# A change to a kernel

A Trainium2 kernel in raw Bass. Each change is traced through the code before it is run; then its result is given, and at the end why.

## The inputs

From the reference program:

~~~python
D_MODEL = 1024
BATCH = 1
SEQ = 512
DEPTH = 1
DEC_BATCH = 8
DEC_SEQ = 8
PAST_LEN = 2048
PAGE_SIZE = 128
N_HEADS = 8
HEAD_DIM = 64
ATT_WIDTH = N_HEADS * HEAD_DIM
IDX_HEADS = 4
IDX_DIM = 64
TOP_K_MAX = 256
Q_BLOCK = 128
ROPE_THETA = 10000.0
POOL_WINDOWS = (2, 4, 8, 16)
POOL_GROUPS = 4
POOL_WIDTH = 512
POOL_GW = POOL_WIDTH // POOL_GROUPS
POOL_STATE = 15
N_EXPERTS = 64
TOP_K_EXPERTS = 8
N_GROUPS = 8
TOPK_GROUPS = 4
EXPERT_DIM = 256
SHARED_DIM = 256
ROUTED_SCALE = 2.5
PLE_DIM = 256
LN_EPS = 1e-5
DN_ALPHA = (2 * DEPTH) ** 0.25
DN_BETA = (8 * DEPTH) ** -0.25
IN_SIZES = (ATT_WIDTH, HEAD_DIM, HEAD_DIM, IDX_HEADS * IDX_DIM, IDX_DIM, IDX_HEADS, POOL_WIDTH, D_MODEL, D_MODEL)
IN_WIDTH = sum(IN_SIZES)
kernel_name = 'dsa_pool_hybrid_moe_step'
~~~

The reference program's inputs, by name, type and shape:

~~~text
x_prompt: float32 [1, 512, 1024]
x_sample: float32 [8, 8, 1024]
cache_k: float32 [1, 160, 128, 64]
cache_v: float32 [1, 160, 128, 64]
cache_kidx: float32 [1, 160, 128, 64]
state_pool: float32 [1, 8, 15, 512]
page_table: int32 [8, 16]
p_prompt: float32 [1, 1, 512, 256]
p_sample: float32 [1, 8, 8, 256]
w_in: float32 [1, 1024, 3524]
w_att_out: float32 [1, 512, 1024]
w_pool_grp: float32 [1, 4, 128, 128]
pool_scale: float32 [1, 512]
w_pool_out: float32 [1, 512, 1024]
w_out: float32 [1, 1024, 1024]
ln1_g: float32 [1, 1024]
ln1_b: float32 [1, 1024]
w_router: float32 [1, 1024, 64]
router_bias: float32 [1, 64]
w_exp13: float32 [1, 64, 1024, 512]
w_exp2: float32 [1, 64, 256, 1024]
w_sh13: float32 [1, 1024, 512]
w_sh2: float32 [1, 256, 1024]
ln2_g: float32 [1, 1024]
ln2_b: float32 [1, 1024]
w_ple_in: float32 [1, 256, 1024]
w_ple_gate: float32 [1, 1024, 1024]
~~~

## The kernel

This version passes the check below. Parts that the changes do not touch are left out, as marked.

~~~python
from contextlib import ExitStack
import concourse.bass as bass
from concourse import mybir
P = 128
D = 1024
KT = D // P
SEQ = 512
DB = 8
DT = 8
NS = DB * DT
NTOK = SEQ + NS
PAST = 2048
# ... lines 13 to 21 left out
NE = 64
# ... lines 23 to 33 left out
BIG = 8192.0
# ... lines 35 to 44 left out
AX = mybir.AxisListType.X
ROWS = [128, 128, 128, 128, 64]
IN_QUADRANT = [1, 3, 0, 2]
IDX_AT = [32 * IN_QUADRANT.index(i) for i in range(4)]
NT = len(ROWS)
# ... lines 50 to 62 left out
def constants():
# ... lines 64 to 82 left out
    put("tbase", np.tile((128.0 * np.arange(5) - BIG)[None, :], (P, 1)))
# ... lines 84 to 97 left out
    put("mine", (owner[:, None, :] == np.arange(2)[None, :, None]).reshape(6, P).T)
    put("quarter", (4 * BIG + p // 32)[:, None])
# ... lines 100 to 104 left out
    cs, sn = np.cos(ang.astype(np.float64)).astype(np.float32), np.sin(ang.astype(np.float64)).astype(np.float32)
    rot = np.zeros((NT * P, 2, HD), np.float32)
    rot[:NTOK, 0] = np.concatenate([cs, cs], 1)
# ... lines 108 to 115 stand in the diff
    def turn_in(t):
        add(("xT", t, 0), "act")
# ... lines 118 to 201 left out
        add(("mT", t, 1), "dve")
    def turn_h(t):
# ... lines 204 to 229 stand in the diff
    NB = 6
    number, bank_of, prev = {}, {}, {}
    count = {"act": 0, "dve": 0}
    last_in = [None] * NB
    for n, (key, who) in enumerate(jobs):
        count[who] += 1
        number[key] = (who, count[who])
# ... lines 237 to 240 left out
    with ctx:
        def sem(name):
            return ctx.enter_context(nc.semaphore(name))
        KB = 1024
# ... lines 245 to 249 left out
        C0, SMALL, RING, GATE = 0, 7 * KB, 14 * KB, 46 * KB
        assert NCONST * 4 <= SMALL
        LG = GATE + 40 * KB
# ... lines 253 to 257 left out
        PV = QT + 18 * KB
        def const(name, rows=P):
            of, w = CONSTS[name]
            return at(C0 + 4 * of, w, rows)
# ... lines 262 to 321 left out
        att = at(GATE + 9216, 512)
        probsT = [at(GATE + 11264 + 2 * KB * s, 512) for s in range(2)]
# ... lines 324 to 331 left out
        mT = [at(GATE + TILE_AT[t], KT * ROWS[t]).rearrange("p (k n) -> p k n", k=KT) for t in range(NT)]
# ... lines 333 to 335 left out
        wrout = at(PV + 28 * KB, KT * NE).rearrange("p (k e) -> p k e", k=KT)
        rbias = at(PV + 30 * KB, NE)
# ... lines 338 to 340 left out
        R0 = PV + 8 * KB
        sS = at(R0, NT * NE).rearrange("p (t e) -> p t e", t=NT)
        selM = at(R0 + 1280, NT * NE).rearrange("p (t e) -> p t e", t=NT)
        sbt = at(R0 + 2560, NE)
        g88 = at(R0 + 2816, NE).rearrange("p (g k) -> p g k", g=8)
        gsum = at(R0 + 3072, 8)
        gtop = at(R0 + 3104, 8)
        grest = at(R0 + 3136, 8)
        gmask = at(R0 + 3328, 8)
        gadd = at(R0 + 3360, 8)
        msk = at(R0 + 3392, NE)
        e8 = at(R0 + 3648, 8)
        repl = at(R0 + 3680, NE)
        ggate = at(R0 + 3936, NE)
# ... lines 355 to 361 stand in the diff
        shaT = [at(SHARED_T_AT[t], 2 * ROWS[t]).rearrange("p (k n) -> p k n", k=2) for t in range(NT)]
        VF = 9
        V8 = at(SMALL, NT * NE * VF // 2).bitcast(BF16).rearrange("p (t e k) -> p t e k", t=NT, e=NE)
        posm = at(RING + 24 * KB + 1280, NT * NE).rearrange("p (t e) -> p t e", t=NT)
# ... lines 366 to 370 left out
        w13 = [at(LG + 16 * KB * s, KT * 512).rearrange("p (k n) -> p k n", k=KT) for s in range(4)]
        w13_rows = [at(LG + 16 * KB * s, KT * 512)for s in range(4)]
# ... lines 373 to 376 left out
        xg_cols = [x.rearrange("p (j k a) -> p k j a", j=4, k=KT) for x in xg]
        hp = xr
        xgT = [at(PV + (16 + 4 * s) * KB, D).rearrange("p (k n) -> p k n", k=KT) for s in range(2)]
        ye = [at(PV + 24 * KB, D), at(GATE + 8 * KB, D)]
        onehot = [at(RING + 24 * KB + 2560 * s, NT * P // 2).bitcast(BF16).rearrange("p (t n) -> p t n", t=NT) for s in range(2)]
        esig = [at(GATE + (12 + s) * KB, ED) for s in range(2)]
        eact = [at(GATE + (14 + s) * KB, ED) for s in range(2)]
        posm2 = at(PV + 29 * KB + 512, NT * NE).rearrange("p (t e) -> p t e", t=NT)
        onehot2 = at(PV + 28 * KB, NT * P // 2).bitcast(BF16).rearrange("p (t n) -> p t n", t=NT)
        eactT = [at(GATE + (16 + s) * KB, 2 * P).rearrange("p (k n) -> p k n", k=2) for s in range(2)]
# ... lines 387 to 390 left out
        longest = at(SMALL + 6560, 8, 1)
        blocks_f = at(SMALL + 6592, 8, 1)
        blocks_i = at(SMALL + 6628, 1, 1).bitcast(I32)
        wo1 = at(LG + 72 * KB, KT * 512).rearrange("p (k n) -> p k n", k=KT)
# ... lines 395 to 408 left out
        ps = [ctx.enter_context(nc.psum_tensor(f"ps{i}", [P, 512], F32)) for i in range(8)]
# ... lines 410 to 455 left out
        step = sem("vector_step")
# ... lines 457 to 472 left out
        att_ready = sem("att_ready")
# ... lines 474 to 481 left out
        routed = sem("routed")
        shsig_ready = sem("shared_sigmoid_ready")
        sh_done = sem("shared_done")
        sha_ready = sem("shared_act_ready")
        part_up = sem("shared_part_up")
        part_taken = sem("shared_part_taken")
        w13_in = [sem(f"up_weights_in{s}") for s in range(4)]
        w2_in = [sem(f"down_weights_in{s}") for s in range(4)]
# ... lines 490 to 499 left out
        ranked = sem("places_in_lists_ready")
# ... lines 501 to 519 left out
        ov_s = sem("further_scattered")
        shifted = sem("further_block_shifted")
# ... lines 522 to 527 stand in the diff
        fifth_in = sem("first_tile_choice_five_in")
        last_in_ = sem("first_tile_last_choices_in")
# ... lines 530 to 549 left out
        def filled(eng, key):
            who, n = number[key]
            eng.wait_ge(bank_filled[who], n)
        def read(eng, key):
            who, n = number[key]
            eng.wait_ge(bank_read[who], n)
        def half(b, t, c):
            return b[64 * c:64 * c + NS] if t == 4 else b[0:ROWS[t]]
        def claim(pe, key):
            order["pe"].append(key)
            if prev[key]:
                read(pe, prev[key])
            return ps[bank_of[key]]
        def take(eng, key):
            order[number[key][0]].append(key)
            filled(eng, key)
            return ps[bank_of[key]]
        def fills(ins, key):
            ins.then_inc(bank_filled[number[key][0]], 1)
        def frees(ins, key):
            ins.then_inc(bank_read[number[key][0]], 1)
# ... lines 571 to 574 left out
        def all_rows_stored(eng):
            eng.wait_ge(rows_stored[0], 16 * 3 * 3)
            eng.wait_ge(rows_stored[1], 16 * 3 * 2)
# ... lines 578 to 589 stand in the diff
        def parts_of(k):
            return [divmod(4 * k + i, PARTS) for i in range(4)]
# ... lines 592 to 594 left out
            return (PARTS * e + PARTS - 1) // 4
        def choice_landed(eng, j):
# ... lines 597 to 603 stand in the diff
                with eng.Fori(0, extra) as blk:
                    if before:
# ... lines 606 to 611 stand in the diff
                page = [eng.value_load(pages[0:1, bass.ds(b * NPG + 4 * g4 + j, 1)], min_val=0, max_val=a["n_phys"] - 1) for j in range(4)]
                for j in range(4):
                    for table, dest in parts:
                        eng.dma_start(dest(4 * g4 + j), a[table][0][bass.ds(page[j], 1)].rearrange("a p d -> p (a d)")).then_inc(done, 16)
        def load_keys(eng, b, done, first, last):
            s = b % KEY_SLOTS
            if b >= KEY_SLOTS:
                filled(eng, ("kT", b - KEY_SLOTS, 3))
            load_pages(eng, b, (("cache_kidx", lambda g: knat[s][:, bass.ds(g, 1), 0:IDX][:, 0, :]),
                                ("cache_k", lambda g: knat[s][:, bass.ds(g, 1), IDX:][:, 0, :])), done[s], first, last)
        def load_values(eng, b):
            if b == 3:
                eng.wait_ge(ust_out, 48)
            if b >= 4:
                filled(eng, ("l", (1, 1, 2, 3)[b - 4], H - 1))
            load_pages(eng, b, (("cache_v", lambda g: values[b][:, bass.ds(g, 1), :][:, 0, :]),), v_in[b])
        block = ctx.enter_context(nc.Block())
        @block.sync
        def _(sp):
# ... lines 631 to 639 left out
            sp.dma_start(ring_view("wq")[:, 0:KT // 2, :], RING_ITEMS[0][1][:, 0:KT // 2, :]).then_inc(wq_begun, 16)
            sp.dma_start(ring_view("wq")[:, KT // 2:, :], RING_ITEMS[0][1][:, KT // 2:, :]).then_inc(ring_in[0], 16)
# ... lines 642 to 671 left out
            def load_13(e, s, done=None):
                sp.dma_start(w13_rows[s], a["w_exp13"][0][bass.ds(e, 1)].rearrange("a (p j) n -> p (a j n)", p=P)).then_inc(done or w13_in[s], 16)
            def load_2(e, s, done=None):
                sp.dma_start(w2_rows[s], a["w_exp2"][0][bass.ds(e, 1)].rearrange("a (p j) n -> p (a j n)", p=P)).then_inc(done or w2_in[s], 16)
            read(sp, ("ost", 3))
            sp.dma_start(wo1, wide("w_out", 8, 512, D)).then_inc(wo1_in, 16)
            for s in range(3):
                load_13(s, s)
# ... lines 680 to 697 stand in the diff
                load_13(4 * g + 4, 0)
                if g > 0:
                    sp.wait_ge(down, 6 * g)
                    load_2(4 * g + 2, 2)
                    load_2(4 * g + 3, 3)
                sp.wait_ge(up, 3 * g + 2)
                load_13(4 * g + 5, 1)
                sp.wait_ge(down, 6 * g + 2)
                load_2(4 * g + 4, 0)
                sp.wait_ge(up, 3 * g + 3)
                load_13(4 * g + 6, 2)
                sp.wait_ge(down, 6 * g + 4)
                load_2(4 * g + 5, 1)
                load_13(4 * g + 7, 3)
            load_four(0)
            for g in range(1, NE // 4 - 1):
# ... lines 714 to 717 left out
            def load_unit(n):
# ... lines 719 to 723 left out
                sp.dma_start(yu[b][0:ROWS[t]], y_dram[j * NTOK + P * t:j * NTOK + P * t + ROWS[t], :]).then_inc(yu_in[b], 16)
            def load_choices(i, j0, j1, done):
# ... lines 726 to 730 left out
                else:
                    for j in range(j0, j1):
                        sp.dma_start(yu[j - EARLY][0:ROWS[t]], y_dram[j * NTOK + P * t:j * NTOK + P * t + ROWS[t], :]).then_inc(done, 16)
            load_unit(0)
            load_unit(1)
            sp.wait_ge(up, last_round(NE - 4) + 1)
            for n in range(2, 5):
                load_unit(n)
            sp.wait_ge(down, 2 * (last_round(NE - 5) + 1))
# ... lines 740 to 742 left out
            sp.wait_ge(up, last_round(NE - 3) + 1)
# ... lines 744 to 774 left out
        def _(pool):
            count = [0]
            def link(ins):
                count[0] += 1
                ins.then_inc(pstep, 1)
                pool.wait_ge(pstep, count[0])
# ... lines 781 to 855 left out
            for i, t in enumerate(MIX_ORDER):
                r = ROWS[t]
                pool.wait_ge(var_ready, i + 1)
                nc.gpsimd.tensor_tensor(rstd[0:r, t:t + 1], mv[0:r, t, 1:2], const("mhalf", r), ALU.pow).then_inc(rstd_ready, 1)
# ... lines 860 to 862 left out
            pool.wait_ge(ranked, 1)
# ... lines 864 to 869 left out
            def gather(e, k):
# ... lines 871 to 873 left out
                pool.sem_inc(passed_pool, 1)
# ... lines 875 to 878 left out
            def scatter(e, k):
                pool.wait_ge(ya, e + 1)
                pool.wait_ge(yb, e + 1)
                pool.sem_inc(passed_pool, 1)
# ... lines 883 to 890 left out
            pool.sem_inc(ov_done, 1)
            def further_rows(n, e):
                pool.wait_ge(ov_v, V_STEPS * n + 4)
                pool.sem_inc(passed_pool, 1)
# ... lines 895 to 899 left out
                pool.sem_inc(passed_pool, 1)
# ... lines 901 to 904 left out
                pool.sem_inc(ov_done, 1)
# ... lines 906 to 918 left out
            def add_gated(i):
                t = LAST_ORDER[i]
                r = ROWS[t]
                for c in range(2):
                    n = 2 * i + c
                    cs = slice(512 * c, 512 * c + 512)
                    pool.wait_ge(mul_done, n + 1)
                    nc.gpsimd.tensor_tensor(m[0:r, t, cs], m[0:r, t, cs], sg[n % 4][0:r, :], ALU.add).then_inc(out_ready, 1)
            for i, t in enumerate(LAST_ORDER):
                r = ROWS[t]
                pool.wait_ge(var2, i + 1)
                nc.gpsimd.tensor_tensor(rstdb[0:r, t:t + 1], mvb[0:r, t, 1:2], const("mhalf", r), ALU.pow).then_inc(rstd2, 1)
# ... lines 931 to 933 left out
        def _(act):
# ... lines 935 to 1097 left out
            def scores(t):
                r = ROWS[t]
                bk = take(act, ("r", t))
                frees(nc.scalar.activation(sS[0:r, t, :], bk[0:r, 0:NE], ACT.Sigmoid), ("r", t))
            def permute(i):
                t = MIX_ORDER[i]
                r = ROWS[t]
                act.wait_ge(h_ready, i + 1)
                for c in range(2):
                    ins = copy(hp[0:r, t, 512 * c:512 * c + 512].rearrange("p (q j a) -> p q j a", q=2, j=8, a=32),
                               m[0:r, t, 512 * c:512 * c + 512].rearrange("p (q a j) -> p q j a", q=2, j=8, a=32))
                ins.then_inc(permuted, 1)
            def shared_sigmoid(t):
                filled(act, ("s13", t))
                nc.scalar.activation(shsig[t][0:ROWS[t], :], ps[bank_of[("s13", t)]][0:ROWS[t], 0:ED], ACT.Sigmoid).then_inc(shsig_ready, 1)
            def shared_turned(t):
                r = ROWS[t]
# ... lines 1115 to 1127 stand in the diff
                    act.wait_ge(scattered[k % 2], 8 * e - 8 * (k % 2))
                copy(ye[k % 2][:, 0:512], ps[2][:, :], scale=meta[:, k, 2:3]).then_inc(ya, 1)
# ... lines 1130 to 1141 left out
            def shared_part(n):
                kind, t, c = SHARED_PARTS[n]
                r = ROWS[t]
                if kind == "s13":
                    act.wait_ge(part_up, n + 1)
                    nc.scalar.activation(shsig[t][0:r, :], ps[4][0:r, 0:ED], ACT.Sigmoid).then_inc(shsig_ready, 1)
                elif kind == "s13T":
                    act.wait_ge(part_up, n + 1)
                    copy(shaT[t], ps[4][:, 0:256].rearrange("p (k n) -> p k n", k=2)[:, :, 0:r]).then_inc(part_taken, 1)
            def further_sigmoid(n, e):
                act.wait_ge(ov_p, P_STEPS * n + 3)
# ... lines 1153 to 1162 stand in the diff
                for k in range(UNROLL):
                    expert(UNROLL * q + k, k)
# ... lines 1165 to 1193 left out
        def _(pe):
            mm = nc.tensor.matmul
# ... lines 1196 to 1371 left out
            def turn_att(t):
                pe.wait_ge(att_ready, t + 1)
# ... lines 1374 to 1377 left out
            for n, (t, h) in enumerate(heads):
# ... lines 1379 to 1386 left out
                if h == 0 and t >= 2:
                    pe.wait_ge(att_ready, t - 1)
# ... lines 1389 to 1392 left out
                if h == H - 1:
                    pe.wait_ge(pv_head, n + 1)
                    pe.sem_inc(pv_done, 1)
# ... lines 1396 to 1405 left out
            for p in range(4):
# ... lines 1407 to 1417 left out
                if p >= 2:
                    pe.wait_ge(att_ready, 4 + p - 1)
# ... lines 1420 to 1429 left out
                pe.wait_ge(att_ready, 4 + p + 1)
# ... lines 1431 to 1434 left out
            for t in range(4):
                for c in range(2):
                    key = ("m1", t, c)
                    b = claim(pe, key)
                    for k in range(4):
                        ins = mm(b[0:ROWS[t], :], attnT[:, k, span(t)], w[:, k, 512 * c:512 * c + 512], start=(k == 0), stop=(k == 3))
                    fills(ins, key)
            b = [claim(pe, ("m1", 4, c)) for c in range(2)]
            ins = two_halves(b, lambda k: attnT[:, k, span(4)], lambda k, c: w[:, k, 512 * c:512 * c + 512], 4)
            for c in range(2):
                fills(ins[c], ("m1", 4, c))
# ... lines 1446 to 1449 left out
            read(pe, ("mT", NT - 1, 0))
            read(pe, ("mT", NT - 1, 1))
            pe.wait_ge(wo1_in, 16)
            w = [weights(pe, "wo0"), wo1]
            def turn_h(i):
                t = MIX_ORDER[i]
                pe.wait_ge(h_ready, i + 1)
                for half_ in range(2):
                    turn4(("hT", t, half_), [m[0:ROWS[t], t, P * k:P * k + P] for k in range(4 * half_, 4 * half_ + 4)], ROWS[t])
            def router(t):
                read(pe, ("hT", t, 1))
                b = claim(pe, ("r", t))
                for k in range(KT):
                    ins = mm(b[0:ROWS[t], 0:NE], hT[t][:, k, :], wrout[:, k, :], start=(k == 0), stop=(k == KT - 1))
                fills(ins, ("r", t))
            for i, t in enumerate(MIX_ORDER):
                if t == 4:
                    b = [claim(pe, ("wo", c, 4)) for c in range(2)]
                    ins = two_halves(b, lambda k: mT[4][:, k, :], lambda k, c: w[c][:, k, :], KT)
                    for c in range(2):
                        fills(ins[c], ("wo", c, 4))
                    pe.wait_ge(ln_in, 64)
                    continue
# ... lines 1473 to 1489 stand in the diff
                pe.wait_ge(sha_ready, AHEAD.index(t) + 1)
# ... lines 1491 to 1516 stand in the diff
                if not (isinstance(i, int) and i < 1):
                    pe.wait_ge(meta_ready, i)
                c = parts_of(k)[0][0]
                for t in range(NT):
                    ins = mm(ps[6][:, 0:2 * VF], onehot[k % 2][:, t, :], V8[:, t, bass.ds(8 * q + c, 2), 0:VF].rearrange("p e k -> p (e k)"), start=(t == 0), stop=(t == NT - 1))
                ins.then_inc(list_ready, 1)
            def regroup_list(e, k, bank=5):
                pe.wait_ge(spread_ready, e + 1)
                if not (isinstance(e, int) and e < 1):
                    pe.wait_ge(pieces_ready, e)
                for i in range(2):
                    ins = mm(ps[bank][:, 0:4], regroup, spread_list[k % 2][:, i, :], start=(i == 0), stop=(i == 1))
                ins.then_inc(regrouped, 1)
            def up_x(q, k):
                i = UNROLL * q + k
                for c in firsts(k):
                    pe.wait_ge(w13_in[c % 4], 32 * q + 16 * (c // 4 + 1))
# ... lines 1534 to 1536 left out
                for kk in range(KT):
                    for n, (c, part) in enumerate(parts_of(k)):
                        w = slice(32 * n, 32 * n + 32)
                        ins = mm(ps[k % 2][w, :], xgT[k % 2][:, kk, w], w13[c % 4][:, kk, :], start=(kk == 0), stop=(kk == KT - 1))
                ins.then_inc(up, 1)
            def down_x(q, k):
                i = UNROLL * q + k
                for c in firsts(k):
                    pe.wait_ge(w2_in[c % 4], 32 * q + 16 * (c // 4 + 1))
# ... lines 1546 to 1549 left out
                for h in range(2):
                    for kk in range(2):
                        for n, (c, part) in enumerate(parts_of(k)):
                            w = slice(32 * n, 32 * n + 32)
                            ins = mm(ps[2 + h][w, :], eactT[k % 2][:, kk, w], w2[c % 4][:, kk, 512 * h:512 * h + 512], start=(kk == 0), stop=(kk == 1))
# ... lines 1555 to 1562 left out
            def expert(q, k, first=False, last=False):
# ... lines 1564 to 1570 left out
                if not (last and k >= UNROLL - 4):
                    make_list(q, k + 4)
                if not (last and k >= UNROLL - 3):
                    regroup_list(i + 3, (k + 3) % UNROLL)
# ... lines 1575 to 1578 left out
            def shared_part(n):
                kind, t, c = SHARED_PARTS[n]
# ... lines 1581 to 1583 left out
                if kind == "s13":
                    w = ring_view("sh13")
# ... lines 1586 to 1592 stand in the diff
                    w = weights(pe, "sh2")
                    ins = two_halves([ps[4], ps[4]], lambda k: shaT[4][:, k, :], lambda k, c: w[:, k, 512 * c:512 * c + 512], 2)[1]
                else:
                    w = weights(pe, "sh2")
                    for k in range(2):
# ... lines 1598 to 1604 stand in the diff
                    r = ROWS[t]
                    ins = mm(ps[6][:, 0:VF], onehot2[0:r, t, :], V8[0:r, t, bass.ds(e, 1), 0:VF][:, 0, :], start=(t == 0), stop=(t == NT - 1))
                ins.then_inc(ov_p, 1)
                pe.wait_ge(ov_v, V_STEPS * n + 3)
                for i in range(2):
                    ins = mm(ps[5][:, 0:4], regroup, spread_list[0][:, i, :], start=(i == 0), stop=(i == 1))
# ... lines 1611 to 1613 left out
                for kk in range(KT):
                    ins = mm(ps[0][:, :], xgT[0][:, kk, :], ov_w13[:, kk, :], start=(kk == 0), stop=(kk == KT - 1))
# ... lines 1616 to 1620 left out
                pe.wait_ge(ov_v, V_STEPS * n + 7)
                for c in range(2):
# ... lines 1623 to 1644 stand in the diff
                for k in range(UNROLL):
                    expert(q, k)
# ... lines 1647 to 1660 left out
            for t in range(4):
                r = ROWS[t]
                for c in range(2):
# ... lines 1664 to 1666 left out
                    for k in range(2):
                        ins = mm(ps[2 + c][0:r, :], peT[:, k, span(t)], wpin[:, k, 512 * c:512 * c + 512], start=(k == 0), stop=(k == 1))
# ... lines 1669 to 1702 left out
        def _(dve):
            v = nc.vector
            steps = [0]
            def link(ins):
                steps[0] += 1
                ins.then_inc(step, 1)
                dve.wait_ge(step, steps[0])
            def mine(key):
                read(dve, key)
# ... lines 1712 to 1763 left out
            for n, (t, h) in enumerate([(t, h) for t in range(1, 4) for h in range(IH)]):
# ... lines 1765 to 1772 left out
                if h == IH - 1:
                    dve.wait_ge(rel_used, n + 1)
                    dve.sem_inc(summed, 1)
            def strike_prompt(rounds):
                base = steps[0]
                per = 6
                with dve.Fori(0, rounds) as i:
                    for t in range(1, 4):
                        dve.wait_ge(step, base + per * i + t - 1)
                        dve.sem_inc(passed_dve, 1)
                        v.max(top8[:, t, :], scoreP[t]).then_inc(step, 1)
                    for t in range(1, 4):
                        dve.wait_ge(step, base + per * i + 2 + t)
                        dve.sem_inc(passed_dve, 1)
# ... lines 1787 to 1822 left out
            def weigh(t):
# ... lines 1824 to 1829 left out
                    v.tensor_tensor(att[:, :].rearrange("p (h d) -> p h d", h=H), ps[6 + t % 2][:, :].rearrange("p (h d) -> p h d", h=H),
                                    erec[:, c8:c8 + 8].unsqueeze(2).broadcast_to([P, H, HD]), ALU.mult).then_inc(att_ready, 1)
# ... lines 1832 to 1846 left out
            dve.sem_inc(mask_s, 1)
# ... lines 1848 to 1859 left out
            for p in range(4):
# ... lines 1861 to 1864 left out
                    frees(v.tensor_copy(probsTS[p % 2][:, 4 * i:4 * i + 4, :], b[:, :].rearrange("p (k n) -> p k n", k=4)), ("ps", p, i))
                b = take(dve, ("ps", p, 4))
                frees(v.tensor_copy(probsTS[p % 2][0:DT, NPG, :], b[0:DT, 0:P]), ("ps", p, 4))
# ... lines 1868 to 1870 left out
                v.tensor_scalar(attS, ps[6 + p % 2][:, 0:HD], erec[:, p:p + 1], None, ALU.mult).then_inc(att_ready, 1)
# ... lines 1872 to 1880 left out
            for n, (t, c) in enumerate([(t, c) for t in range(NT) for c in range(2)]):
# ... lines 1882 to 1884 left out
                cs = slice(512 * c, 512 * c + 512)
                frees(v.tensor_tensor(mtmp[n % 2][0:r, :], half(b, t, c), sga[0:r, t, cs], ALU.mult), key)
                mine(key)
                ins = v.tensor_tensor(m[0:r, t, cs], m[0:r, t, cs], mtmp[n % 2][0:r, :], ALU.add)
# ... lines 1889 to 1909 left out
            def list_fields():
                v.tensor_copy(regroup, const("regroup"))
                link(v.memset(V8[NS:P, NT - 1, :, :].rearrange("p e k -> p (e k)"), 0.0))
                v.tensor_copy(V8[:, :, :, 0:4:3].rearrange("p t e k -> p (t e) k"),
# ... lines 1914 to 1920 stand in the diff
                link(v.tensor_tensor(sbt[0:r, :], sr, rbias[0:r, :], ALU.add))
                for g in range(8):
                    ins = v.max(g88[0:r, g, :], sbt[0:r, 8 * g:8 * g + 8])
                link(ins)
                link(v.tensor_tensor(gsum[0:r, :], g88[0:r, :, 0], g88[0:r, :, 1], ALU.add))
                link(v.max(gtop[0:r, :], gsum[0:r, :]))
                link(v.memset(gtop[0:r, 4:8], BARRED))
                link(v.match_replace(grest[0:r, :], gtop[0:r, :], gsum[0:r, :], -2e30))
                link(v.tensor_scalar(gmask[0:r, :], grest[0:r, :], -1.5e30, None, ALU.is_le))
                link(v.tensor_scalar(gadd[0:r, :], gmask[0:r, :], 1e30, -1e30, ALU.mult, ALU.add))
                mk = msk[0:r, :].rearrange("p (g k) -> p g k", g=8)
                link(v.tensor_tensor(mk, sbt[0:r, :].rearrange("p (g k) -> p g k", g=8), gmask[0:r, :].unsqueeze(2).broadcast_to([r, 8, 8]), ALU.mult))
# ... lines 1933 to 1939 stand in the diff
                link(v.tensor_scalar(ggate[0:r, :], ggate[0:r, :], gden[0:r, 1:2], SCALE_ROUTED, ALU.mult, ALU.mult))
                link(v.tensor_copy(V8[0:r, t, :, 6], ggate[0:r, :]))
                link(v.tensor_tensor(gpart[0:r, :], ggate[0:r, :], V8[0:r, t, :, 6], ALU.subtract))
                link(v.tensor_copy(V8[0:r, t, :, 7], gpart[0:r, :]))
# ... lines 1944 to 1950 stand in the diff
                b = take(dve, key)
                dve.wait_ge(shsig_ready, AHEAD.index(t) + 1)
                link(v.tensor_tensor(shact[t][0:r, :], b[0:r, 0:ED], shsig[t][0:r, :], ALU.mult))
                frees(v.tensor_tensor(shact[t][0:r, :], b[0:r, ED:512], shact[t][0:r, :], ALU.mult), key)
# ... lines 1955 to 1966 stand in the diff
                for c in range(2):
                    key = ("wo", c, t)
                    b = take(dve, key)
# ... lines 1970 to 1997 stand in the diff
            def rows_of(k, n, done, src):
                v.tensor_reduce(meta3[:, k % 2, :], src.rearrange("p (f i) -> p f i", i=3), AX, ALU.add).then_inc(done, 1)
                dve.wait_ge(done, n)
                v.tensor_copy(meta[:, k, 2:3], meta3[:, k % 2, 2:3])
                return v.tensor_scalar(metai[:, k, 0:2], meta3[:, k % 2, 0:2], BIG, None, ALU.add)
            def own_fields(k, n):
                mine = const("mine").rearrange("p (k g) -> p k g", g=2)[:, k % 3, :]
                v.tensor_scalar(fields[:, k % 2, :], ps[6][:, 0:VF], mine[:, 0:1], None, ALU.mult).then_inc(fields_ready, 1)
                dve.wait_ge(fields_ready, 2 * n - 1)
                v.scalar_tensor_tensor(out=fields[:, k % 2, :], in0=ps[6][:, VF:2 * VF], scalar=mine[:, 1:2], in1=fields[:, k % 2, :],
                                       op0=ALU.mult, op1=ALU.add).then_inc(fields_ready, 1)
                dve.wait_ge(fields_ready, 2 * n)
            def spread(k, src):
                return v.tensor_tensor(spread_list[k % 2], src[:, 0:2].unsqueeze(2).broadcast_to([P, 2, 4]),
                                       const("slot_of").unsqueeze(1).broadcast_to([P, 2, 4]), ALU.mult)
            def piece_rows(k, bank=5):
                return v.tensor_scalar(pieces[:, k, :], ps[bank][:, 0:4], 4.0, const("quarter"), ALU.mult, ALU.add)
# ... lines 2015 to 2020 left out
            def one_hot(q, k):
                i = UNROLL * q + k
                if not (isinstance(i, int) and i < 2):
                    dve.wait_ge(list_ready, i - 1)
                parts = parts_of(k)
                for c in sorted({c for c, part in parts}):
                    mine_ = [n for n in range(4) if parts[n][0] == c]
                    lo, n = 32 * mine_[0], 32 * len(mine_)
                    ins = slots_of(8 * q + c, onehot[k % 2][:, :, lo:lo + n], posm, 32 * parts[mine_[0]][1], n)
                ins.then_inc(oh_ready, 1)
# ... lines 2031 to 2052 left out
            def shared_part(n):
                kind, t, c = SHARED_PARTS[n]
                r = ROWS[t]
                if kind == "s13T":
# ... lines 2057 to 2063 stand in the diff
                    dve.sem_inc(sha_ready, 1)
                    return
                for c_ in (range(2) if t == 4 else (c,)):
                    cs = slice(512 * c_, 512 * c_ + 512)
                    ins = v.scalar_tensor_tensor(out=m[0:r, t, cs], in0=m[0:r, t, cs], scalar=ALPHA, in1=half(ps[4], t, c_),
                                                 op0=ALU.mult, op1=ALU.add)
                ins.then_inc(part_taken, 1)
                if n == len(SHARED_PARTS) - 1:
# ... lines 2072 to 2079 stand in the diff
                dve.wait_ge(shifted, blk + 1)
                dve.sem_inc(passed_dve, 1)
            def further_steps(n, e):
                dve.wait_ge(ov_done, n + 1)
# ... lines 2084 to 2101 left out
            link(v.tensor_scalar(posm2, posm, float(P - CAP), None, ALU.add))
            rounds = further(dve, further_steps, next_block)
# ... lines 2104 to 2115 stand in the diff
                i = UNROLL * q + k
                if not (last and k >= UNROLL - 3):
# ... lines 2118 to 2124 left out
                if not (last and k >= UNROLL - 5):
                    one_hot(q, k + 5)
# ... lines 2127 to 2171 left out
            def gated(i):
                t = LAST_ORDER[i]
                r = ROWS[t]
                for c in range(2):
                    n = 2 * i + c
                    cs = slice(512 * c, 512 * c + 512)
                    dve.wait_ge(sg_ready, n + 1)
                    v.tensor_tensor(sg[n % 4][0:r, :], pin[t][0:r, cs], sg[n % 4][0:r, :], ALU.mult).then_inc(mul_done, 1)
                    if i == NT - 1:
                        dve.wait_ge(mul_done, n + 1)
                        v.tensor_tensor(m[0:r, t, cs], m[0:r, t, cs], sg[n % 4][0:r, :], ALU.add).then_inc(last_ready, 1)
# ... lines 2183 to 2220 left out
~~~

## The check

Each version is built for the chip and then run in the instruction-level simulator with its race detector on. The run must end, and the outputs must be finite and agree with the reference within bounds. A version can fail by a data race, a semaphore race, a deadlock, NaN or inf, wrong values, a read of memory that it has not written, or a refusal by the build. The simulator fills memory that was never written with NaN and refuses most reads of bytes that still belong to an earlier tile.

## Change 1, to the kernel above

~~~diff
--- before.py
+++ after.py
@@ -108,8 +108,8 @@
     rot[:NTOK, 1] = np.concatenate([-sn, sn], 1)
     return c, rot
 MIX_ORDER = [4, 0, 1, 2, 3]
-AHEAD = [4, 0, 1, 2]
-LATE_TILE = 3
+AHEAD = [4, 0, 1]
+LATE = [2, 3]
 def plan_banks():
     jobs = []
     add = lambda key, who: jobs.append((key, who))
@@ -204,26 +204,20 @@
         add(("hT", t, 0), "act")
         add(("hT", t, 1), "act")
     for i, t in enumerate(MIX_ORDER):
-        for c in range(2):
-            add(("wo", c, t), "dve")
+        add(("wo", 0, t), "dve")
         if i >= 1:
             turn_h(MIX_ORDER[i - 1])
+        add(("wo", 1, t), "dve")
+        if i >= 1:
             add(("r", MIX_ORDER[i - 1]), "act")
     last = MIX_ORDER[-1]
     add(("s13", AHEAD[0]), "dve")
     turn_h(last)
-    for t in MIX_ORDER[:3]:
-        add(("rank", t), "dve")
     add(("r", last), "act")
     add(("s13", AHEAD[1]), "dve")
-    for t in MIX_ORDER[3:]:
-        add(("rank", t), "dve")
-    add(("count",), "dve")
     add(("s13", AHEAD[2]), "dve")
-    for t in AHEAD[:3]:
+    for t in AHEAD:
         add(("s13T", t), "act")
-    add(("s13", AHEAD[3]), "dve")
-    add(("s13T", AHEAD[3]), "act")
     return jobs
 def build(nc, a, o):
     jobs = plan_banks()
@@ -355,7 +349,7 @@
         gden = at(R0 + 4192, 4)
         incl = at(R0 + 4208, NE)
         gpart = at(R0 + 4464, NE)
-        SHARED_AT = {4: R0 + 8 * KB, 0: R0 + 9 * KB, 1: R0 + 10 * KB, 2: R0 + 11 * KB, 3: GATE + 19 * KB}
+        SHARED_AT = {4: R0 + 8 * KB, 0: R0 + 9 * KB, 1: GATE + 19 * KB, 2: GATE + 19 * KB, 3: GATE + 19 * KB}
         shsig = [at(SHARED_AT[t], ED) for t in range(NT)]
         shact = shsig
         SHARED_T_AT = {4: RING + 28 * KB, 0: RING + 28 * KB + 512, 1: RING + 29 * KB + 512, 2: RING + 30 * KB + 512, 3: GATE + 18 * KB}
@@ -522,6 +516,8 @@
         ov_m = sem("further_meta_summed")
         ov_u = sem("further_silu_done")
         ov_done = sem("further_rounds_done")
+        ov_back = sem("fourth_experts_weights_back")
+        rank_made = sem("ranks_summed")
         yu_in = [sem(f"early_choice_in{b}") for b in range(6)]
         y_added = sem("early_choices_added")
         first_in = sem("first_tile_choices_two_to_four_in")
@@ -578,12 +574,13 @@
         def span(t):
             return slice(P * t, P * t + ROWS[t])
         V_STEPS, P_STEPS = 7, 5
-        SHARED_PARTS = [("s2", 4, 0), ("s2", 0, 0), ("s2", 0, 1), ("s13", LATE_TILE, 0), ("s2", 1, 0), ("s13T", LATE_TILE, 0),
-                        ("s2", 1, 1), ("s2", 2, 0), ("s2", 2, 1), ("s2", 3, 0), ("s2", 3, 1)]
-        PART_EVERY = 3
+        SHARED_PARTS = [("s2", 4, 0), ("s13", 2, 0), ("s2", 0, 0), ("s13T", 2, 0), ("s2", 0, 1), ("s13", 3, 0), ("s2", 1, 0),
+                        ("s13T", 3, 0), ("s2", 1, 1), ("s2", 2, 0), ("s2", 2, 1), ("s2", 3, 0), ("s2", 3, 1)]
+        PART_ROUNDS = [1 + 11 * n // 4 for n in range(len(SHARED_PARTS))]
         def part_of_round(i):
-            n, off = divmod(i - 1, PART_EVERY)
-            return n if off == 0 and 0 <= n < len(SHARED_PARTS) else None
+            return PART_ROUNDS.index(i) if i in PART_ROUNDS else None
+        def late_count(t):
+            return len(AHEAD) + LATE.index(t) + 1
         EARLY_UNITS = [(j, t) for j in range(EARLY) for t in LAST_ORDER]
         UNIT_BUFFER = [n % 6 for n in range(len(EARLY_UNITS))]
         UNIT_USE = [n // 6 + 1 for n in range(len(EARLY_UNITS))]
@@ -597,7 +594,7 @@
             last = last_round(NE - TOPE + j)
             eng.wait_ge(scattered[0], 16 * (last // 2 + 1))
             eng.wait_ge(scattered[1], 16 * ((last + 1) // 2))
-        def further(eng, body, before=None):
+        def further(eng, body, before=None, after=None):
             eng.wait_ge(ov_v, 1)
             extra = eng.value_load(blocks_i[0:1, 0:1], min_val=0, max_val=(NTOK - CAP + P - 1) // P)
             with eng.If(extra > 0):
@@ -606,6 +603,8 @@
                         before(blk)
                     with eng.Fori(0, NE) as e:
                         body(blk * NE + e, e)
+                if after:
+                    after(extra * NE)
             return extra * NE
         def load_pages(eng, b, parts, done, first=0, last=NPG):
             with eng.Fori(first // 4, last // 4) as g4:
@@ -680,18 +679,22 @@
             load_ring("sh13")
             load_ring("sh2")
             read(sp, ("wo", 1, MIX_ORDER[-1]))
-            for s in range(1, 3):
+            for s in range(1, 4):
                 load_2(s, s)
             sp.wait_ge(h_stored, 16 * NT)
             load_2(0, 0)
+            load_13(3, 3)
             def further_weights(n, e):
+                sp.wait_ge(w13_in[3], 16)
+                sp.wait_ge(w2_in[3], 16)
                 sp.wait_ge(ov_done, n + 1)
                 load_13(e, 3, ov_w)
                 load_2(e, 3, ov_w)
-            rounds = further(sp, further_weights)
-            sp.wait_ge(ov_done, rounds + 1)
-            load_13(3, 3)
-            load_2(3, 3)
+            def fourth_back(rounds):
+                sp.wait_ge(ov_done, rounds + 1)
+                load_13(3, 3, ov_back)
+                load_2(3, 3, ov_back)
+            further(sp, further_weights, after=fourth_back)
             gate_w = a["w_ple_gate"][0].rearrange("(k p) n -> p k n", p=P)
             def load_four(g):
                 sp.wait_ge(up, 3 * g + 1)
@@ -1115,13 +1118,11 @@
                 bk = take(act, ("s13T", t))
                 frees(copy(shaT[t], bk[:, 0:256].rearrange("p (k n) -> p k n", k=2)[:, :, 0:r]), ("s13T", t))
             for i, t in enumerate(MIX_ORDER):
-                if i == NT - 1:
-                    shared_sigmoid(AHEAD[0])
                 h_turned(t)
+                permute(i)
                 scores(t)
-                permute(i)
+            shared_sigmoid(AHEAD[0])
             shared_sigmoid(AHEAD[1])
-            shared_sigmoid(AHEAD[2])
             def y_half(e, k):
                 act.wait_ge(down, 2 * e + 1)
                 if not (isinstance(e, int) and e < 2):
@@ -1153,10 +1154,9 @@
                 nc.scalar.activation(esig2, ps[0][:, 0:ED], ACT.Sigmoid).then_inc(ov_a, 1)
             rounds = further(act, further_sigmoid)
             act.wait_ge(ov_done, rounds + 1)
-            for t in AHEAD[:3]:
+            shared_sigmoid(AHEAD[2])
+            for t in AHEAD:
                 shared_turned(t)
-            shared_sigmoid(AHEAD[3])
-            shared_turned(AHEAD[3])
             for k in range(UNROLL):
                 expert(k, k, first=True)
             for q in range(1, ROUNDS // UNROLL - 1):
@@ -1473,17 +1473,18 @@
                 for c in range(2):
                     b = claim(pe, ("wo", c, t))
                     for k in range(KT):
-                        if c == 1 and k == KT // 2:
-                            turn_h(i - 1)
+                        if c == 1 and k == 3:
+                            router(MIX_ORDER[i - 1])
                         ins = mm(b[:, :], mT[t][:, k, :], w[c][:, k, :], start=(k == 0), stop=(k == KT - 1))
                     fills(ins, ("wo", c, t))
-                router(MIX_ORDER[i - 1])
-            def shared_up(t, between=None):
+                    if c == 0:
+                        turn_h(i - 1)
+            def shared_up(t, between):
                 w = weights(pe, "sh13")
                 b = claim(pe, ("s13", t))
                 for k in range(KT):
-                    if k == KT // 2 and between:
-                        between()
+                    if k in between:
+                        between[k]()
                     ins = mm(b[0:ROWS[t], :], hT[t][:, k, :], w[:, k, :], start=(k == 0), stop=(k == KT - 1))
                 fills(ins, ("s13", t))
             def shared_turn(t):
@@ -1491,26 +1492,26 @@
                 turn4(("s13T", t), [shact[t][0:ROWS[t], P * k:P * k + P] for k in range(2)], ROWS[t])
             def rank(i):
                 t = MIX_ORDER[i]
-                key = ("rank", t)
                 pe.wait_ge(routed, i + 1)
-                b = claim(pe, key)
-                r = ROWS[t]
+                r = ROWS[t]
+                b, cs = ps[6 if i < 3 else 7], slice(NE * i, NE * i + NE)
                 for n, u in enumerate(MIX_ORDER[:i]):
-                    mm(b[0:r, 0:NE], const("ones", ROWS[u])[:, 0:r], selM[0:ROWS[u], u, :], start=(n == 0), stop=False)
-                fills(mm(b[0:r, 0:NE], const("upper", r)[:, 0:r], selM[0:r, t, :], start=(i == 0), stop=True), key)
-            shared_up(AHEAD[0])
-            turn_h(NT - 1)
-            for i in range(3):
-                rank(i)
+                    mm(b[0:r, cs], const("ones", ROWS[u])[:, 0:r], selM[0:ROWS[u], u, :], start=(n == 0), stop=False)
+                mm(b[0:r, cs], const("upper", r)[:, 0:r], selM[0:r, t, :], start=(i == 0), stop=True).then_inc(rank_made, 1)
+            def first_ranks():
+                pe.wait_ge(att_ready, 8)
+                for i in range(3):
+                    rank(i)
+            def last_ranks():
+                pe.wait_ge(routed, NT)
+                for t in range(NT):
+                    ins = mm(ps[7][0:1, NE * NT:NE * NT + NE], const("ones", ROWS[t])[:, 0:1], selM[0:ROWS[t], t, :], start=(t == 0), stop=(t == NT - 1))
+                ins.then_inc(rank_made, 1)
+                for i in range(3, NT):
+                    rank(i)
+            shared_up(AHEAD[0], {2: first_ranks, 5: lambda: turn_h(NT - 1)})
             router(MIX_ORDER[-1])
-            shared_up(AHEAD[1])
-            for i in range(3, NT):
-                rank(i)
-            b = claim(pe, ("count",))
-            for t in range(NT):
-                ins = mm(b[0:1, 0:NE], const("ones", ROWS[t])[:, 0:1], selM[0:ROWS[t], t, :], start=(t == 0), stop=(t == NT - 1))
-            fills(ins, ("count",))
-            shared_up(AHEAD[2])
+            shared_up(AHEAD[1], {4: last_ranks})
             def make_list(q, k):
                 i = UNROLL * q + k
                 pe.wait_ge(oh_ready, i + 1)
@@ -1586,7 +1587,7 @@
                     for k in range(KT):
                         ins = mm(ps[4][0:r, :], hT[t][:, k, :], w[:, k, :], start=(k == 0), stop=(k == KT - 1))
                 elif kind == "s13T":
-                    pe.wait_ge(sha_ready, len(AHEAD) + 1)
+                    pe.wait_ge(sha_ready, late_count(t))
                     for k in range(2):
                         ins = nc.tensor.transpose(ps[4][:, P * k:P * k + r], shact[t][0:r, P * k:P * k + P], ident[0:r, 0:r])
                 elif t == 4:
@@ -1598,7 +1599,7 @@
                         ins = mm(ps[4][0:r, :], shaT[t][:, k, :], w[:, k, 512 * c:512 * c + 512], start=(k == 0), stop=(k == 1))
                 ins.then_inc(part_up, 1)
             def further_products(n, e):
-                read(pe, ("s13", AHEAD[2]))
+                read(pe, ("s13", AHEAD[1]))
                 read(pe, ("r", MIX_ORDER[-1]))
                 pe.wait_ge(ov_v, V_STEPS * n + 2)
                 for t in range(NT):
@@ -1623,22 +1624,20 @@
                     for kk in range(2):
                         ins = mm(ps[2 + c][:, :], eactT2[:, kk, :], ov_w2[:, kk, 512 * c:512 * c + 512], start=(kk == 0), stop=(kk == 1))
                 ins.then_inc(ov_p, 1)
-            rounds = further(pe, further_products)
+            def fourth_back(rounds):
+                pe.wait_ge(ov_back, 32)
+            rounds = further(pe, further_products, after=fourth_back)
             pe.wait_ge(ov_v, rounds * V_STEPS + 1)
             make_list(0, 0)
-            for t in AHEAD[:3]:
-                shared_turn(t)
-            def second_list():
-                regroup_list(0, 0, 7)
-                make_list(0, 1)
-            shared_up(AHEAD[3], second_list)
-            regroup_list(1, 1, 7)
+            shared_up(AHEAD[2], {2: lambda: regroup_list(0, 0, 7), 4: lambda: make_list(0, 1), 6: lambda: regroup_list(1, 1, 7)})
             make_list(0, 2)
-            shared_turn(AHEAD[3])
+            shared_turn(AHEAD[0])
             regroup_list(2, 2, 7)
             make_list(0, 3)
-            read(pe, ("s13T", AHEAD[3]))
-            read(pe, ("s13", AHEAD[3]))
+            for t in AHEAD[1:]:
+                shared_turn(t)
+            read(pe, ("s13T", AHEAD[2]))
+            read(pe, ("s13", AHEAD[2]))
             for k in range(UNROLL):
                 expert(0, k, first=True)
             for q in range(1, ROUNDS // UNROLL - 1):
@@ -1914,7 +1913,7 @@
                               const("tokid")[:, 0:1].unsqueeze(2).broadcast_to([P, NT * NE, 2]))
                 v.tensor_copy(V8[:, :, :, 1], const("tbase").unsqueeze(2).broadcast_to([P, NT, NE]))
                 v.memset(V8[:, :, :, 2:6:3].rearrange("p t e k -> p (t e) k"), 0.0)
-            def route(t):
+            def select(t):
                 r = ROWS[t]
                 read(dve, ("r", t))
                 sr = sS[0:r, t, :]
@@ -1933,7 +1932,10 @@
                 link(v.tensor_tensor(mk, mk, gadd[0:r, :].unsqueeze(2).broadcast_to([r, 8, 8]), ALU.add))
                 link(v.max(e8[0:r, :], msk[0:r, :]))
                 link(v.match_replace(repl[0:r, :], e8[0:r, :], msk[0:r, :], -2e30))
-                link(v.tensor_scalar(selM[0:r, t, :], repl[0:r, :], -1.5e30, None, ALU.is_le))
+                v.tensor_scalar(selM[0:r, t, :], repl[0:r, :], -1.5e30, None, ALU.is_le).then_inc(routed, 1)
+            def weigh_choices(t):
+                r, sr = ROWS[t], sS[0:ROWS[t], t, :]
+                dve.wait_ge(routed, MIX_ORDER.index(t) + 1)
                 link(v.tensor_tensor(ggate[0:r, :], sr, selM[0:r, t, :], ALU.mult))
                 link(v.tensor_reduce(gden[0:r, 0:1], ggate[0:r, :], AX, ALU.add))
                 link(v.reciprocal(gden[0:r, 1:2], gden[0:r, 0:1]))
@@ -1944,7 +1946,7 @@
                 v.tensor_tensor(V8[0:r, t, :, 8], gpart[0:r, :], V8[0:r, t, :, 7], ALU.subtract)
                 link(v.tensor_tensor_scan(incl[0:r, :], const("ones", r)[:, 0:NE], selM[0:r, t, :], 0.0, ALU.mult, ALU.add))
                 link(v.tensor_tensor(incl[0:r, :], incl[0:r, :], selM[0:r, t, :], ALU.subtract))
-                v.tensor_scalar(V8[0:r, t, :, 4], incl[0:r, :], float(NTOK), P * t - BIG, ALU.mult, ALU.add).then_inc(routed, 1)
+                link(v.tensor_scalar(V8[0:r, t, :, 4], incl[0:r, :], float(NTOK), P * t - BIG, ALU.mult, ALU.add))
             def shared_act(t):
                 r = ROWS[t]
                 key = ("s13", t)
@@ -1955,12 +1957,10 @@
                 mine(key)
                 dve.sem_inc(sha_ready, 1)
             def place(t):
-                r = ROWS[t]
-                key = ("rank", t)
-                b = take(dve, key)
-                frees(v.scalar_tensor_tensor(out=posm[0:r, t, :], in0=b[0:r, 0:NE], scalar=1.0, in1=selM[0:r, t, :],
-                                             op0=ALU.add, op1=ALU.mult), key)
-                mine(key)
+                r, i = ROWS[t], MIX_ORDER.index(t)
+                dve.wait_ge(rank_made, 3 if i < 3 else NT + 1)
+                link(v.scalar_tensor_tensor(out=posm[0:r, t, :], in0=ps[6 if i < 3 else 7][0:r, NE * i:NE * i + NE], scalar=1.0, in1=selM[0:r, t, :],
+                                            op0=ALU.add, op1=ALU.mult))
                 link(v.tensor_scalar(posm[0:r, t, :], posm[0:r, t, :], -1.0, None, ALU.add))
             for i, t in enumerate(MIX_ORDER):
                 r = ROWS[t]
@@ -1970,28 +1970,28 @@
                     cs = slice(512 * c, 512 * c + 512)
                     frees(v.scalar_tensor_tensor(out=m[0:r, t, cs], in0=xr[0:r, t, cs], scalar=ALPHA, in1=half(b, t, c),
                                                  op0=ALU.mult, op1=ALU.add), key)
+                    if c == 0 and i >= 1:
+                        select(MIX_ORDER[i - 1])
                 mine(("wo", 1, t))
                 norm_stats(t, stat6, mv, var_ready)
                 norm_apply(t, mv, rstd, rstd_ready, lng, lnb, h_ready, i)
                 if i == 0:
                     list_fields()
                 else:
-                    route(MIX_ORDER[i - 1])
-            shared_act(AHEAD[0])
+                    weigh_choices(MIX_ORDER[i - 1])
+            link(v.memset(posm[64:P, NT - 1, :], -BIG))
             for t in MIX_ORDER[:3]:
                 place(t)
-            route(MIX_ORDER[-1])
-            shared_act(AHEAD[1])
-            for t in MIX_ORDER[3:]:
-                place(t)
-            b = take(dve, ("count",))
-            frees(v.tensor_reduce(longest[:, 0:1], b[0:1, 0:NE], AX, ALU.max), ("count",))
-            mine(("count",))
-            link(v.memset(posm[64:P, NT - 1, :], -BIG))
-            dve.sem_inc(ranked, 1)
+            select(MIX_ORDER[-1])
+            weigh_choices(MIX_ORDER[-1])
+            dve.wait_ge(rank_made, NT + 1)
+            link(v.tensor_reduce(longest[:, 0:1], ps[7][0:1, NE * NT:NE * NT + NE], AX, ALU.max))
             link(v.tensor_scalar(blocks_f[:, 0:4], const("blocks", 1), longest[:, 0:1], None, ALU.is_lt))
             link(v.tensor_reduce(blocks_f[:, 4:5], blocks_f[:, 0:4], AX, ALU.add))
             v.tensor_copy(blocks_i, blocks_f[:, 4:5]).then_inc(ov_v, 1)
+            for t in MIX_ORDER[3:]:
+                place(t)
+            dve.sem_inc(ranked, 1)
             def slots_of(e, out, places, first, n):
                 return v.tensor_tensor(out, const("iota")[:, first:first + n].unsqueeze(1).broadcast_to([P, NT, n]),
                                        places[:, :, bass.ds(e, 1)].broadcast_to([P, NT, n]), ALU.is_equal)
@@ -2057,7 +2057,7 @@
                     return
                 dve.wait_ge(part_up, n + 1)
                 if kind == "s13":
-                    dve.wait_ge(shsig_ready, len(AHEAD) + 1)
+                    dve.wait_ge(shsig_ready, late_count(t))
                     link(v.tensor_tensor(shact[t][0:r, :], ps[4][0:r, 0:ED], shsig[t][0:r, :], ALU.mult))
                     v.tensor_tensor(shact[t][0:r, :], ps[4][0:r, ED:512], shact[t][0:r, :], ALU.mult).then_inc(part_taken, 1)
                     dve.wait_ge(part_taken, n + 1)
@@ -2072,8 +2072,6 @@
                     dve.wait_ge(part_taken, n + 1)
                     dve.sem_inc(sh_done, 1)
             one_hot(0, 0)
-            one_hot(0, 1)
-            shared_act(AHEAD[2])
             def next_block(blk):
                 dve.wait_ge(ov_done, blk * NE + 1)
                 v.tensor_scalar(posm2, posm2, -float(P), None, ALU.add).then_inc(shifted, 1)
@@ -2104,12 +2102,12 @@
             dve.wait_ge(ov_done, rounds + 1)
             for e in range(3):
                 make_meta(e, e)
+                one_hot(0, e + 1)
                 make_pieces(e, e, 7)
-                one_hot(0, e + 2)
-                if e == 1:
-                    shared_act(AHEAD[3])
+                shared_act(AHEAD[e])
+            one_hot(0, 4)
             dve.wait_ge(permuted, NT)
-            for t in AHEAD:
+            for t in AHEAD[:2]:
                 filled(dve, ("s13T", t))
             turn_x(0, 0)
             def expert(q, k, first=False, last=False):
~~~

### Trace

1. Hunks in order.
- `AHEAD = [4, 0, 1]`, `LATE = [2, 3]`: fewer tiles ahead.
- `plan_banks`: hT jobs move between the two wo jobs; `rank` and `count` jobs go.
- `SHARED_AT`: tiles 1, 2, 3 all at GATE+19 KB.
- Two semaphores, `ov_back` and `rank_made`.
- `SHARED_PARTS` has 13 entries, `PART_ROUNDS`, `late_count`; `further` gains `after`.
- SP: `load_2(3, 3)` and `load_13(3, 3)` issue early; reload on `ov_back`.
- ACT: `permute` before `scores`; sigmoids and turns move.
- PE: router inside wo1, ranks in ps[6]/ps[7] inside `shared_up`, prologue reordered, `further_products` waits on `AHEAD[1]`.
- DVE: `route` becomes `select` and `weigh_choices`; `place` reads ps[6]/ps[7]; `shared_act` moves behind the further rounds.

2. Does claim order match the jobs? Jobs per later tile: wo0, hT0, hT1, wo1, r. PE claims wo0, then `turn_h(i - 1)`, then wo1, then r at `k == 3`. The tail is s13 A0, hT, hT, r, s13 A1, s13 A2, three s13T; PE claims exactly these. DVE takes s13 in order A0, A1, A2; ACT takes hT, hT, r per tile, then s13T. All three agree.

3. Could the wo loop lock? At i=1 DVE frees wo0, then `select(MIX_ORDER[0])` waits for r of tile 4. PE meanwhile runs `turn_h(0)` (h_ready 1, already given), claims wo1, and routes at k=3 after ACT's `h_turned`. ACT's `permute(0)` waits h_ready 1, also met. DVE's read of r precedes its take of wo1, while PE needs nothing further from DVE for wo1 than earlier frees if banks rotate; the assignment lines are left out. At i=4 the same pattern holds with tile 2. The loop moves.

4. The ranks. `rank(i)` writes columns 64i of ps[6] for i<3 and of ps[7] after. `build` has `NB = 6`, so neither is a planned bank. The earlier users are the attention products, read by DVE with `att_ready`: 4 in `weigh`, 4 for p, and `pe.wait_ge(att_ready, 8)` covers them. Each group closes before the next `start=True`, so the Trainium skill's PSUM page, where a first matmul clears written-bits across the bank but not data, leaves earlier columns intact.

5. Is there a bank collision while DVE reads? `rank_made` counts 3 for ps[6], then count 4, ranks 5 and 6. `place` of the first three waits 3, when PE has only ps[7] work left. The read of `longest` waits `NT + 1` = 6, after which PE leaves ps[7] until `regroup_list`, behind spread_ready. `make_list(0, 0)` rewrites ps[6] only after oh_ready 1, which follows every `place`.

6. Order at the tail. `first_ranks` needs routed 3, from `select` at i=3. DVE then waits rank_made 3, does `select(last)`, which needs r; PE reaches `turn_h(4)` at k=5 with h_ready 5 given, then the router. `last_ranks` waits routed 5, given by that select. No cycle appears.

7. `select` ends in an unlinked write of `selM` that increments `routed`; `weigh_choices` waits `routed` at index+1, so the same-engine read is ordered. `rank` reads selM behind the same semaphore. V8 is no longer promised by `routed`, but `make_list` reads it behind `oh_ready`, later on DVE.

8. The moved memset of `posm` lies in the ring region. It follows takes of both wo banks of the last tile, so the last wo matmuls have completed; sh13 plus sh2 need 16+8 KB, and where they sit is left out.

9. Prologue with no further rounds. DVE e=0: `make_meta` (list 1), `one_hot(0,1)`, `make_pieces` (regrouped 1 at k=2), `shared_act(A0)`. PE k=4 `make_list(0,1)` has oh_ready 2 and meta_ready 1; k=6 has spread 2 and pieces 1. e=1 gives oh_ready 3 for `make_list(0,2)`. e=2: `make_meta(2,2)`, `one_hot(0,3)`; PE turns A0 on sha_ready 1, regroups 2, and `make_list(0,3)` has oh_ready 4. `shared_act(A2)` needs shsig_ready 3, given after `shared_up(A2)` ends. `one_hot(0,4)` needs list_ready 3. It runs through.

10. The shared GATE+19 KB. Tile 1 is transposed by PE, which then waits `read(pe, ("s13T", AHEAD[2]))` before any part. Tile 2's sigmoid waits part_up 2, later on PE. Tile 3's waits part_up 6, after tile 2's transposes at part_up 4. sha_ready runs 3, 4, 5, matching `late_count`. `xgT[0]` at PV+16..20 KB now overlaps only tiles 4 and 0, hence the wait on `AHEAD[:2]`. What lived at GATE+19 KB before is partly unseen.

11. PART_ROUNDS: 1, 3, 6, 9, 12, 14, 17, 20, 23, 25, 28, 31, 34. All differ and stay below 48. The last early-choice loads wait near round 44.

12. SP's early loads. `load_13(3, 3)` waits h_stored with `load_2(0, 0)`; `load_2(3, 3)` follows the last wo read. w13_in[3] and w2_in[3] still receive 16 once each before the rounds; reloads use `ov_back` at 32, both DMAs. The regions' older tenants are left out.

13. The further branch. `further_products` does `read(pe, ("s13", AHEAD[1]))`. DVE now frees that bank in `shared_act(AHEAD[1])`, placed after `dve.wait_ge(ov_done, rounds + 1)`. With extra > 0, PE would wait for DVE, DVE for ov_done, and Pool's ov_done needs PE's products: a cycle. Does it run? The block is under `eng.If(extra > 0)`, taken only if some list exceeds CAP. With 576 tokens, 8 of 64 experts, the mean list is 72; CAP is not printed. With PARTS = 3, it would be 96. This hang is data-dependent, not certain.

14. Weighing. The only fault found is the hang in the overflow branch, which probably stays closed for these balanced draws. On the ordinary path the riskiest new access is the rank read from ps[6]/ps[7], closed by `dve.wait_ge(rank_made, 3 if i < 3 else NT + 1)`. A pass is the likelier forecast, with a deadlock as the alternative if a list overflows.

Verdict before the run: it passes the check (chance of passing: 69 in 100).

### Result

The version passed the check.

## Why change 1 passed

A near version failed with a data race:

~~~text
PsumBankConflict: PSUM bank conflict (core 0): DVE READ(ps6) and the earlier PE WRITE(ps6) both use PSUM bank 6, partitions 0-31, and nothing orders them: the earlier instruction is PE instruction #1309 and engine DVE is only synchronized with PE instructions through #1304.
Prior Instruction I-7858 :  PE Matmult out=[dt.float32@ps6_set+128:[[512, 128], [1, 64]]] in=[dt.float32@arena_set+47280:[[53200, 128], [1, 64]], dt.float32@arena_set+128:[[53200, 128], [1, 128]]] start_tensor_calc=False stop_tensor_calc=True tile_size=(128, 128) tile_position=(0, 0)  update:S[ranks_summed]++1
[cut]
~~~

From that version to this one:

~~~diff
--- before.py
+++ after.py
@@ -1495,8 +1495,8 @@
                 pe.wait_ge(routed, i + 1)
                 r = ROWS[t]
-                cs = slice(NE * i, NE * i + NE)
+                b, cs = ps[6 if i < 3 else 7], slice(NE * i, NE * i + NE)
                 for n, u in enumerate(MIX_ORDER[:i]):
-                    mm(ps[6][0:r, cs], const("ones", ROWS[u])[:, 0:r], selM[0:ROWS[u], u, :], start=(n == 0), stop=False)
-                mm(ps[6][0:r, cs], const("upper", r)[:, 0:r], selM[0:r, t, :], start=(i == 0), stop=True).then_inc(rank_made, 1)
+                    mm(b[0:r, cs], const("ones", ROWS[u])[:, 0:r], selM[0:ROWS[u], u, :], start=(n == 0), stop=False)
+                mm(b[0:r, cs], const("upper", r)[:, 0:r], selM[0:r, t, :], start=(i == 0), stop=True).then_inc(rank_made, 1)
             def first_ranks():
                 pe.wait_ge(att_ready, 8)
@@ -1506,5 +1506,5 @@
                 pe.wait_ge(routed, NT)
                 for t in range(NT):
-                    ins = mm(ps[6][0:1, NE * NT:NE * NT + NE], const("ones", ROWS[t])[:, 0:1], selM[0:ROWS[t], t, :], start=(t == 0), stop=(t == NT - 1))
+                    ins = mm(ps[7][0:1, NE * NT:NE * NT + NE], const("ones", ROWS[t])[:, 0:1], selM[0:ROWS[t], t, :], start=(t == 0), stop=(t == NT - 1))
                 ins.then_inc(rank_made, 1)
                 for i in range(3, NT):
@@ -1959,6 +1959,6 @@
             def place(t):
                 r, i = ROWS[t], MIX_ORDER.index(t)
-                dve.wait_ge(rank_made, i + 1 if i < 3 else i + 2)
-                link(v.scalar_tensor_tensor(out=posm[0:r, t, :], in0=ps[6][0:r, NE * i:NE * i + NE], scalar=1.0, in1=selM[0:r, t, :],
+                dve.wait_ge(rank_made, 3 if i < 3 else NT + 1)
+                link(v.scalar_tensor_tensor(out=posm[0:r, t, :], in0=ps[6 if i < 3 else 7][0:r, NE * i:NE * i + NE], scalar=1.0, in1=selM[0:r, t, :],
                                             op0=ALU.add, op1=ALU.mult))
                 link(v.tensor_scalar(posm[0:r, t, :], posm[0:r, t, :], -1.0, None, ALU.add))
@@ -1985,6 +1985,6 @@
             select(MIX_ORDER[-1])
             weigh_choices(MIX_ORDER[-1])
-            dve.wait_ge(rank_made, 4)
-            link(v.tensor_reduce(longest[:, 0:1], ps[6][0:1, NE * NT:NE * NT + NE], AX, ALU.max))
+            dve.wait_ge(rank_made, NT + 1)
+            link(v.tensor_reduce(longest[:, 0:1], ps[7][0:1, NE * NT:NE * NT + NE], AX, ALU.max))
             link(v.tensor_scalar(blocks_f[:, 0:4], const("blocks", 1), longest[:, 0:1], None, ALU.is_lt))
             link(v.tensor_reduce(blocks_f[:, 4:5], blocks_f[:, 0:4], AX, ALU.add))
~~~

The easiest place to break was DVE reading rank sums while PE still forms later ones in the same bank. The near version put all five ranks and the count in `ps[6]`, and `place` waited only `i + 1` for the first three tiles.

The message names PE #1309, a write at `ps6_set+128` that updates `ranks_summed`: columns 128 to 191, so `rank(2)`. DVE was ordered only through #1304. Ranks 0, 1 and 2 issue 1, 2 and 3 matmuls, so #1304 is likely the end of `rank(0)` and the read likely the first `place`. Its columns 0 to 63 are disjoint from 128 to 191, but the bank is the same. The message states that rule, and the Trainium skill's PSUM page agrees: a different address in one bank and quadrant still collides.

Here `ps[6 if i < 3 else 7]` splits the ranks, and the count goes to `ps[7]`. `dve.wait_ge(rank_made, 3 if i < 3 else NT + 1)` delays each read until its bank is finished: increments 1 to 3 are ranks 0 to 2, 4 is the count, 5 and 6 are ranks 3 and 4. The read for `longest` also waits 6. PE returns to `ps[6]` in `make_list` behind `oh_ready`, which follows every `place`, and to `ps[7]` in `regroup_list` behind `spread_ready`.

On a chip. No chip run of this version is shown, and a pass in the simulator leaves that open.

The trace in hindsight. The forecast was right, decided by step 5: the near version counted `rank_made` in the same order, but lacked the second bank and the waits for 3 and 6 that let each bank finish before DVE reads it. 

Steps 3, 8, 10 and 12 lean on left-out lines for bank rotation, ring places and earlier tenants; the pass settles those for this run. Step 14's "probably stays closed" was a guess. The hang in step 13 is in the passing version: `read(pe, ("s13", AHEAD[1]))` needs a free that DVE issues only after `dve.wait_ge(ov_done, rounds + 1)`. By the printed lines a run with `extra > 0` would stick there, so the passing run cannot have taken that branch; the branch is not run.

To carry over. When several matmul results are packed into one PSUM bank and quadrant and another engine reads the early ones, check that its wait covers every write to that bank and quadrant that is not itself ordered behind the read, not just the write to its columns. When a bank's reader moves behind a loop, check that no wait inside that loop, even under a rarely taken `If`, still needs that reader.
